# Rotary half-swap of the first layer's early query and key tiles moved from TensorE matmuls to SBUF-to-SBUF DMAs

A Trainium2 kernel in raw Bass, reviewed for correctness before it was run.

## The reference

~~~python
import jax
import jax.numpy as jnp
from jax import lax
import numpy as np
D_MODEL = 1024
BATCH = 1
SEQ = 256
DEPTH = 2
CTX_LEN = 256
GRID_W = 64
N_MOD = 9
NORM_EPS = 1e-6
D_FF = 2816
ATTN_HEADS = 8
ATTN_KV_HEADS = 2
ATTN_GROUP = ATTN_HEADS // ATTN_KV_HEADS
ATTN_HEAD_DIM = 128
WINDOW = 128
ATTN_BLOCK = 128
ROPE_THETA = 10000.0
GLA_HEADS = 4
GLA_KEY_DIM = 128
GLA_VALUE_DIM = 256
GLA_GATE_RANK = 16
GLA_GATE_TEMP = 16.0
GLA_CHUNK = 64
ATTN_Q_W = ATTN_HEADS * ATTN_HEAD_DIM
ATTN_KV_W = ATTN_KV_HEADS * ATTN_HEAD_DIM
GLA_K_W = GLA_HEADS * GLA_KEY_DIM
GLA_V_W = GLA_HEADS * GLA_VALUE_DIM
CTX_SIDE_COLS = (ATTN_KV_W, ATTN_KV_W, GLA_K_W, GLA_V_W, GLA_GATE_RANK, GLA_GATE_RANK)
QUERY_SIDE_COLS = (ATTN_Q_W, GLA_K_W, GLA_V_W, D_MODEL, D_MODEL)
N_CTX_SIDE = sum(CTX_SIDE_COLS)
IN_COLS = N_CTX_SIDE + sum(QUERY_SIDE_COLS)
kernel_name = 'hybrid_flow_backbone_block'
def split_cols(z, sizes):
    idx = [int(i) for i in np.cumsum(sizes)[:-1]]
    return jnp.split(z, idx, axis=-1)
def flip_time(t):
    return jnp.flip(t, axis=1)
def rmsnorm(x, w):
    x32 = x.astype(jnp.float32)
    y = x32 * lax.rsqrt(jnp.mean(x32 * x32, axis=-1, keepdims=True) + NORM_EPS)
    return (y * w.astype(jnp.float32)).astype(x.dtype)
def adaln(cond, w, b):
    m = (cond @ w + b)[..., None, :]
    return jnp.split(m, N_MOD, axis=-1)
def modulate(h, shift, scale):
    return h * (1 + scale) + shift
def swiglu(h, w13, w2):
    up, gate = jnp.split(h @ w13, 2, axis=-1)
    return (jax.nn.silu(gate) * up) @ w2
def axial_rope_tables(n_tokens):
    rows = n_tokens // GRID_W
    row = jnp.repeat(jnp.arange(rows), GRID_W).astype(jnp.float32)
    col = jnp.tile(jnp.arange(GRID_W), rows).astype(jnp.float32)
    half = ATTN_HEAD_DIM // 2
    inv_freq = ROPE_THETA ** (-jnp.arange(0, half, 2, dtype=jnp.float32) / half)
    ang_r = row[:, None] * inv_freq[None, :]
    ang_c = col[:, None] * inv_freq[None, :]
    return (jnp.cos(ang_r), jnp.sin(ang_r), jnp.cos(ang_c), jnp.sin(ang_c))
def rotate_pairs(x, cos, sin):
    x1, x2 = jnp.split(x.astype(jnp.float32), 2, axis=-1)
    cos = cos[:, None, :]
    sin = sin[:, None, :]
    return jnp.concatenate([x1 * cos - x2 * sin, x1 * sin + x2 * cos], axis=-1)
def axial_rope(x, tabs):
    cos_r, sin_r, cos_c, sin_c = tabs
    x_row, x_col = jnp.split(x, 2, axis=-1)
    return jnp.concatenate([rotate_pairs(x_row, cos_r, sin_r), rotate_pairs(x_col, cos_c, sin_c)], axis=-1).astype(x.dtype)
def window_attention(q, k, v, kc, vc, sink):
    B, S = q.shape[:2]
    L = kc.shape[1]
    nb = S // ATTN_BLOCK
    scale = ATTN_HEAD_DIM ** -0.5
    qb = q.reshape(B, nb, ATTN_BLOCK, ATTN_KV_HEADS, ATTN_GROUP, ATTN_HEAD_DIM)
    def band(t):
        tp = jnp.pad(t, ((0, 0), (ATTN_BLOCK, ATTN_BLOCK), (0, 0), (0, 0)))
        tp = tp.reshape(B, nb + 2, ATTN_BLOCK, ATTN_KV_HEADS, ATTN_HEAD_DIM)
        return jnp.concatenate([tp[:, :-2], tp[:, 1:-1], tp[:, 2:]], axis=2)
    kw, vw = band(k), band(v)
    qi = jnp.arange(ATTN_BLOCK)[:, None]
    kj = jnp.arange(3 * ATTN_BLOCK)[None, :] - ATTN_BLOCK
    key_pos = jnp.arange(nb)[:, None, None] * ATTN_BLOCK + kj[None]
    mask = (jnp.abs(kj - qi) <= WINDOW)[None] & (key_pos >= 0) & (key_pos < S)
    s_win = jnp.einsum('bnqhgd,bnkhd->bnhgqk', qb, kw).astype(jnp.float32) * scale
    s_win = jnp.where(mask[None, :, None, None], s_win, -jnp.inf)
    s_ctx = jnp.einsum('bnqhgd,blhd->bnhgql', qb, kc).astype(jnp.float32) * scale
    s_sink = jnp.broadcast_to(sink.reshape(ATTN_KV_HEADS, ATTN_GROUP, 1, 1).astype(jnp.float32), s_ctx.shape[:-1] + (1,))
    p = jax.nn.softmax(jnp.concatenate([s_win, s_ctx, s_sink], axis=-1), axis=-1).astype(v.dtype)
    p_win = p[..., :3 * ATTN_BLOCK]
    p_ctx = p[..., 3 * ATTN_BLOCK:3 * ATTN_BLOCK + L]
    o = jnp.einsum('bnhgqk,bnkhd->bnqhgd', p_win, vw) + jnp.einsum('bnhgql,blhd->bnqhgd', p_ctx, vc)
    return o.reshape(B, S, ATTN_Q_W)
def context_attention(qc, kc, vc, sink):
    B, L = qc.shape[:2]
    scale = ATTN_HEAD_DIM ** -0.5
    qg = qc.reshape(B, L, ATTN_KV_HEADS, ATTN_GROUP, ATTN_HEAD_DIM)
    s = jnp.einsum('blhgd,bmhd->bhglm', qg, kc).astype(jnp.float32) * scale
    s_sink = jnp.broadcast_to(sink.reshape(ATTN_KV_HEADS, ATTN_GROUP, 1, 1).astype(jnp.float32), s.shape[:-1] + (1,))
    p = jax.nn.softmax(jnp.concatenate([s, s_sink], axis=-1), axis=-1).astype(vc.dtype)
    o = jnp.einsum('bhglm,bmhd->blhgd', p[..., :L], vc)
    return o.reshape(B, L, ATTN_Q_W)
def gla_log_decay(lowrank, w, b):
    B, T = lowrank.shape[:2]
    logit = (lowrank @ w + b).astype(jnp.float32)
    return (jax.nn.log_sigmoid(logit) / GLA_GATE_TEMP).reshape(B, T, GLA_HEADS, GLA_KEY_DIM)
def gla_chunk_scan(q, k, v, g, s0):
    B, T, H, dk = q.shape
    dv = v.shape[-1]
    nc = T // GLA_CHUNK
    out_dtype = v.dtype
    def chunks(t):
        return jnp.moveaxis(t.astype(jnp.float32).reshape(B, nc, GLA_CHUNK, H, t.shape[-1]), 1, 0)
    causal = jnp.tril(jnp.ones((GLA_CHUNK, GLA_CHUNK), dtype=bool))
    def step(s, inp):
        qc, kc, vc, gc = inp
        b = jnp.cumsum(gc, axis=1)
        o_inter = jnp.einsum('bchd,bhde->bche', qc * jnp.exp(b), s)
        diff = b[:, :, None] - b[:, None, :]
        decay = jnp.exp(jnp.where(causal[None, :, :, None, None], diff, -jnp.inf))
        a = jnp.einsum('bijhd,bjhd->bhij', qc[:, :, None] * decay, kc)
        o_intra = jnp.einsum('bhij,bjhe->bihe', a, vc)
        b_last = b[:, -1]
        s_new = jnp.exp(b_last)[..., None] * s + jnp.einsum('bchd,bche->bhde', kc * jnp.exp(b_last[:, None] - b), vc)
        return s_new, o_inter + o_intra
    s_final, o = lax.scan(step, s0.astype(jnp.float32), (chunks(q), chunks(k), chunks(v), chunks(g)))
    o = jnp.moveaxis(o, 0, 1).reshape(B, T, H, dv).astype(out_dtype)
    return o, s_final
def gla_final_state(k, v, g):
    k = k.astype(jnp.float32)
    v = v.astype(jnp.float32)
    b = jnp.cumsum(g.astype(jnp.float32), axis=1)
    w = jnp.exp(b[:, -1:] - b)
    return jnp.einsum('bthd,bthe->bhde', k * w, v)
def gla_output(o, r, w):
    B, T = r.shape[:2]
    return rmsnorm(o, w).reshape(B, T, GLA_V_W) * jax.nn.silu(r)
def merge_branches(y_attn, y_gla, gate_a, gate_g, w_ba, w_bg, w_out):
    return (jax.nn.sigmoid(gate_a) * (y_attn @ w_ba) + jax.nn.sigmoid(gate_g) * (y_gla @ w_bg)) @ w_out
def mixer(h, hc, w_in, q_norm_w, k_norm_w, sink, gw_f, gb_f, gw_b, gb_b, gla_norm_w, w_ba, w_bg, w_out, tabs, need_ctx_out):
    B, S, _ = h.shape
    L = hc.shape[1]
    ak, av, gk, gv, glr_f, glr_b, aq, gq, gr, gate_a, gate_g = split_cols(h @ w_in, CTX_SIDE_COLS + QUERY_SIDE_COLS)
    akc, avc, gkc, gvc, glrc_f, glrc_b = split_cols(hc @ w_in[:, :N_CTX_SIDE], CTX_SIDE_COLS)
    q = axial_rope(rmsnorm(aq.reshape(B, S, ATTN_HEADS, ATTN_HEAD_DIM), q_norm_w), tabs)
    k = axial_rope(rmsnorm(ak.reshape(B, S, ATTN_KV_HEADS, ATTN_HEAD_DIM), k_norm_w), tabs)
    v = av.reshape(B, S, ATTN_KV_HEADS, ATTN_HEAD_DIM)
    kc = rmsnorm(akc.reshape(B, L, ATTN_KV_HEADS, ATTN_HEAD_DIM), k_norm_w)
    vc = avc.reshape(B, L, ATTN_KV_HEADS, ATTN_HEAD_DIM)
    y_attn = window_attention(q, k, v, kc, vc, sink)
    gla_scale = GLA_KEY_DIM ** -0.5
    qg = gq.reshape(B, S, GLA_HEADS, GLA_KEY_DIM) * gla_scale
    kg = gk.reshape(B, S, GLA_HEADS, GLA_KEY_DIM)
    vg = gv.reshape(B, S, GLA_HEADS, GLA_VALUE_DIM)
    g_f = gla_log_decay(glr_f, gw_f, gb_f)
    g_b = gla_log_decay(glr_b, gw_b, gb_b)
    kgc = gkc.reshape(B, L, GLA_HEADS, GLA_KEY_DIM)
    vgc = gvc.reshape(B, L, GLA_HEADS, GLA_VALUE_DIM)
    gc_f = gla_log_decay(glrc_f, gw_f, gb_f)
    gc_b = gla_log_decay(glrc_b, gw_b, gb_b)
    if need_ctx_out:
        aqc, gqc, grc, gate_ac, gate_gc = split_cols(hc @ w_in[:, N_CTX_SIDE:], QUERY_SIDE_COLS)
        qc = rmsnorm(aqc.reshape(B, L, ATTN_HEADS, ATTN_HEAD_DIM), q_norm_w)
        yc_attn = context_attention(qc, kc, vc, sink)
        qgc = gqc.reshape(B, L, GLA_HEADS, GLA_KEY_DIM) * gla_scale
        zero = jnp.zeros((B, GLA_HEADS, GLA_KEY_DIM, GLA_VALUE_DIM), jnp.float32)
        oc_f, s_f = gla_chunk_scan(qgc, kgc, vgc, gc_f, zero)
        oc_b, s_b = gla_chunk_scan(flip_time(qgc), flip_time(kgc), flip_time(vgc), flip_time(gc_b), zero)
        yc_gla = gla_output(oc_f + flip_time(oc_b), grc, gla_norm_w)
        yc = merge_branches(yc_attn, yc_gla, gate_ac, gate_gc, w_ba, w_bg, w_out)
    else:
        s_f = gla_final_state(kgc, vgc, gc_f)
        s_b = gla_final_state(flip_time(kgc), flip_time(vgc), flip_time(gc_b))
        yc = None
    o_f, _ = gla_chunk_scan(qg, kg, vg, g_f, s_f)
    o_b, _ = gla_chunk_scan(flip_time(qg), flip_time(kg), flip_time(vg), flip_time(g_b), s_b)
    y_gla = gla_output(o_f + flip_time(o_b), gr, gla_norm_w)
    y = merge_branches(y_attn, y_gla, gate_a, gate_g, w_ba, w_bg, w_out)
    return y, yc
def setup_inputs(seed: int = 0) -> dict:
    key = jax.random.key(seed)
    ks = jax.random.split(key, 24)
    f32 = jnp.float32
    def nrm(k, shape, scale):
        return jax.random.normal(k, shape, f32) * scale
    return {
        'x': nrm(ks[0], (BATCH, SEQ, D_MODEL), 1.0),
        'c': nrm(ks[1], (BATCH, D_MODEL), 1.0),
        'ctx': nrm(ks[2], (BATCH, CTX_LEN, D_MODEL), 1.0),
        'c_ctx': nrm(ks[3], (D_MODEL,), 1.0),
        'w_mod': nrm(ks[4], (DEPTH, D_MODEL, N_MOD * D_MODEL), 0.5 * D_MODEL ** -0.5),
        'b_mod': nrm(ks[5], (DEPTH, N_MOD * D_MODEL), 0.02),
        'norm_w': 1.0 + nrm(ks[6], (DEPTH, 3, D_MODEL), 0.02),
        'ffn1_w13': nrm(ks[7], (DEPTH, D_MODEL, 2 * D_FF), D_MODEL ** -0.5),
        'ffn1_w2': nrm(ks[8], (DEPTH, D_FF, D_MODEL), D_FF ** -0.5),
        'ffn2_w13': nrm(ks[9], (DEPTH, D_MODEL, 2 * D_FF), D_MODEL ** -0.5),
        'ffn2_w2': nrm(ks[10], (DEPTH, D_FF, D_MODEL), D_FF ** -0.5),
        'w_in': nrm(ks[11], (DEPTH, D_MODEL, IN_COLS), D_MODEL ** -0.5),
        'q_norm_w': 1.0 + nrm(ks[12], (DEPTH, ATTN_HEAD_DIM), 0.02),
        'k_norm_w': 1.0 + nrm(ks[13], (DEPTH, ATTN_HEAD_DIM), 0.02),
        'attn_sink': nrm(ks[14], (DEPTH, ATTN_HEADS), 0.5),
        'gla_gate_w_fwd': nrm(ks[15], (DEPTH, GLA_GATE_RANK, GLA_K_W), GLA_GATE_RANK ** -0.5),
        'gla_gate_b_fwd': nrm(ks[16], (DEPTH, GLA_K_W), 0.1),
        'gla_gate_w_bwd': nrm(ks[17], (DEPTH, GLA_GATE_RANK, GLA_K_W), GLA_GATE_RANK ** -0.5),
        'gla_gate_b_bwd': nrm(ks[18], (DEPTH, GLA_K_W), 0.1),
        'gla_norm_w': 1.0 + nrm(ks[19], (DEPTH, GLA_VALUE_DIM), 0.02),
        'w_branch_attn': nrm(ks[20], (DEPTH, ATTN_Q_W, D_MODEL), ATTN_Q_W ** -0.5),
        'w_branch_gla': nrm(ks[21], (DEPTH, GLA_V_W, D_MODEL), GLA_V_W ** -0.5),
        'w_out': nrm(ks[22], (DEPTH, D_MODEL, D_MODEL), D_MODEL ** -0.5),
    }
def reference(x, c, ctx, c_ctx, w_mod, b_mod, norm_w, ffn1_w13, ffn1_w2, ffn2_w13, ffn2_w2, w_in, q_norm_w, k_norm_w, attn_sink, gla_gate_w_fwd, gla_gate_b_fwd, gla_gate_w_bwd, gla_gate_b_bwd, gla_norm_w, w_branch_attn, w_branch_gla, w_out):
    tabs = axial_rope_tables(x.shape[1])
    cond = jax.nn.silu(c)
    cond_ctx = jax.nn.silu(c_ctx)
    xc = ctx
    for l in range(DEPTH):
        last = l == DEPTH - 1
        m = adaln(cond, w_mod[l], b_mod[l])
        mc = adaln(cond_ctx, w_mod[l], b_mod[l])
        x = x + 0.5 * m[2] * swiglu(modulate(rmsnorm(x, norm_w[l, 0]), m[0], m[1]), ffn1_w13[l], ffn1_w2[l])
        xc = xc + 0.5 * mc[2] * swiglu(modulate(rmsnorm(xc, norm_w[l, 0]), mc[0], mc[1]), ffn1_w13[l], ffn1_w2[l])
        h = modulate(rmsnorm(x, norm_w[l, 1]), m[3], m[4])
        hc = modulate(rmsnorm(xc, norm_w[l, 1]), mc[3], mc[4])
        y, yc = mixer(h, hc, w_in[l], q_norm_w[l], k_norm_w[l], attn_sink[l],
                      gla_gate_w_fwd[l], gla_gate_b_fwd[l], gla_gate_w_bwd[l], gla_gate_b_bwd[l],
                      gla_norm_w[l], w_branch_attn[l], w_branch_gla[l], w_out[l], tabs, not last)
        x = x + m[5] * y
        x = x + 0.5 * m[8] * swiglu(modulate(rmsnorm(x, norm_w[l, 2]), m[6], m[7]), ffn2_w13[l], ffn2_w2[l])
        if not last:
            xc = xc + mc[5] * yc
            xc = xc + 0.5 * mc[8] * swiglu(modulate(rmsnorm(xc, norm_w[l, 2]), mc[6], mc[7]), ffn2_w13[l], ffn2_w2[l])
    return x
_drawn_inputs = setup_inputs
def setup_inputs(seed=0):
    import zlib
    import numpy as np
    out = dict(_drawn_inputs(seed))
    spreads = {}
    factors = {'norm_w': 6.308,
     'q_norm_w': 8.0,
     'k_norm_w': 8.0,
     'attn_sink': 8.0,
     'gla_gate_w_fwd': 2.927,
     'gla_gate_b_fwd': 8.0,
     'gla_gate_w_bwd': 2.771,
     'gla_gate_b_bwd': 8.0,
     'gla_norm_w': 8.0}
    for name, (base, spread) in spreads.items():
        noise = np.random.default_rng([zlib.crc32(name.encode()), seed]).standard_normal(out[name].shape)
        drawn = base * np.exp(spread * noise) if base else spread * noise
        out[name] = jnp.asarray(drawn.astype(out[name].dtype))
    for name, factor in factors.items():
        out[name] = (out[name] * factor).astype(out[name].dtype)
    return out
~~~

## The kernel before

This version passed the check below.

Parts that the change does not touch are left out, as marked.

~~~python
from contextlib import ExitStack
import numpy as np
import concourse.bass as bass
import concourse.mybir as mybir
F32 = mybir.dt.float32
F32R = mybir.dt.float32r
U8 = mybir.dt.uint8
ALU = mybir.AluOpType
ACT = mybir.ActivationFunctionType
AX = mybir.AxisListType
P = 128
D = 1024
LN_EXP = "natural_log_exp_and_others"
KT = D // P
S = 256
T2 = 2 * S
NTB = T2 // P
DEPTH = 2
N_MOD = 9
EPS = 1e-6
D_FF = 2816
FT = D_FF // P
GROUPS = FT // 2
HEADS = 8
KVH = 2
GRP = HEADS // KVH
SCALE = P ** -0.5
GH = 4
DV = 256
RANK = 16
TEMP = 16.0
UW = 256
UN = KT * UW
COL = dict(ak=0, av=256, gk=512, gv=1024, lr=2048, aq=2080, gq=3104, gr=3616, ga=4640, gg=5664)
LEVELS = [64, 32, 16, 8, 4, 2, 1]
MW = 2048
MOD_Q = 4
MOD_M = 32
MODS = DEPTH * N_MOD
FIRST_MODS = MW // D
MODS_IN_FFN = [(2, 6), (8, 4), (12, 5), (17, 1)]
LAST_MOD = MODS - 1
X_ONLY = N_MOD + 5
# ... lines 44 to 62 left out
START = schedule()
N_UNITS = START["end"]
MOD_STEPS = [(3, 2, 3, 3, 2, 3, 2) + (3, 3, 2, 3, 2, 3, 2) + (3, 2, 3, 3, 2, 3, 2),
# ... lines 66 to 80 left out
def hybrid_backbone(nc, a, out):
    ctx = ExitStack()
    with ctx:
        def sb(name, shape, dt=F32, stack=ctx):
            return stack.enter_context(nc.sbuf_tensor(name, shape, dt))
        def sem(name):
            return ctx.enter_context(nc.semaphore(name))
        PS = ctx.enter_context(nc.psum_tensor("PS", [P, 8, 512], F32))
# ... lines 89 to 92 left out
        WH = sb("WH", [P, 2, UN], F32R)
        WL = sb("WL", [P, 2, UN], F32R)
# ... lines 95 to 99 left out
        Q_NORM, K_NORM, BIAS_F, BIAS_B, GLA_NORM = 0, 2, 4, 12, 20
# ... lines 101 to 105 left out
        ropeC = sb("ropeC", [P, S])
        ropeS = sb("ropeS", [P, S])
        amask = sb("amask", [P, 2, P])
        lmask = sb("lmask", [P, len(LEVELS), P], U8)
# ... lines 110 to 132 left out
        with ExitStack() as r:
            actH = sb("actH", [P, KT, T2], F32R, stack=r)
            actL = sb("actL", [P, KT, T2], F32R, stack=r)
            with ExitStack() as r2:
# ... lines 137 to 144 left out
                qrs = sb("qrs", [P, 2, T2], stack=r2)
                qn = sb("qn", [P, 2, T2], stack=r2)
                qt = sb("qt", [P, 2, 2, S], stack=r2)
                gw_raw = sb("gw_raw", [2 * RANK, 2, GH * P], stack=r2)
            with ExitStack() as r2:
# ... lines 150 to 155 left out
                with ExitStack() as r3:
# ... lines 157 to 162 left out
                    A = mrow
# ... lines 164 to 207 left out
        mod_t = sem("mod_t")
        coefg_ready = sem("coefg_ready")
        mod_done = sem("mod_done")
        coef_ready = sem("coef_ready")
        sq_done = sem("sq_done")
        sq_add = sem("sq_add")
        sq_add_c = sem("sq_add_c")
        ss_done = sem("ss_done")
        ln_done = sem("ln_done")
        rstd_done = sem("rstd_done")
        xn_done = sem("xn_done")
        h_hi = sem("h_hi")
        h_ready = sem("h_ready")
        silu_done = sem("silu_done")
        gated_a = sem("gated_a")
        gated_b = sem("gated_b")
        gate_in = [sem("gate_in0"), sem("gate_in1")]
        hid_hi = sem("hid_hi")
        hid_lo = sem("hid_lo")
        v_hi = sem("v_hi")
        v_ready = sem("v_ready")
        qk_sq = sem("qk_sq")
        qk_ss = sem("qk_ss")
        qk_ln = sem("qk_ln")
        qk_rs = sem("qk_rs")
        qk_n = sem("qk_n")
        qk_swap = sem("qk_swap")
        qk_parts = sem("qk_parts")
        qk_rot = sem("qk_rot")
        qk_hi = sem("qk_hi")
        qk_ready = sem("qk_ready")
        at_score = sem("at_score")
        at_masked = sem("at_masked")
        at_max = sem("at_max")
        at_negmax = sem("at_negmax")
        ident_in = sem("ident_in")
        lmask_in = sem("lmask_in")
        lmask_ready = sem("lmask_ready")
        at_nm = sem("at_nm")
        at_exp = sem("at_exp")
        at_den = sem("at_den")
        at_rden = sem("at_rden")
        at_prob = sem("at_prob")
        at_t = sem("at_t")
        at_pth = sem("at_pth")
        at_ptl = sem("at_ptl")
        at_out = sem("at_out")
        at_yh = sem("at_yh")
        at_yl = sem("at_yl")
        ga_raw = sem("ga_raw")
        gg_raw = sem("gg_raw")
        sig_done = sem("sig_done")
        br_part = sem("br_part")
        br_done = sem("br_done")
        m_hi = sem("m_hi")
# ... lines 263 to 287 left out
        o_rs = sem("o_rs")
        on_ready = sem("on_ready")
        ot_done = sem("ot_done")
        yg_f = sem("yg_f")
        yg_hi = sem("yg_hi")
        yg_ready = sem("yg_ready")
        out_t = sem("out_t")
        out_ready = sem("out_ready")
        win_d = [a["w_in"][l].rearrange("(k p) c -> p k c", p=P) for l in range(DEPTH)]
        w13_d = [a[w][l].rearrange("(k p) c -> p k c", p=P) for l in range(DEPTH) for w in ("ffn1_w13", "ffn2_w13")]
        w2_d = [a[w][l].rearrange("(k p) c -> p k c", p=P) for l in range(DEPTH) for w in ("ffn1_w2", "ffn2_w2")]
        wba_d = [a["w_branch_attn"][l].rearrange("(k p) c -> p k c", p=P) for l in range(DEPTH)]
        wbg_d = [a["w_branch_gla"][l].rearrange("(k p) c -> p k c", p=P) for l in range(DEPTH)]
        wout_d = [a["w_out"][l].rearrange("(k p) c -> p k c", p=P) for l in range(DEPTH)]
        def half(t, par, e, rows):
            if rows:
                return t[:, par, e * UN // 2:(e + 1) * UN // 2]
            return t[:, par, :].rearrange("p (k e c) -> p e k c", k=KT, e=2)[:, e]
        def tokens(k):
            return T2 if k < 3 else S
        def ffn_norm(k):
            return 3 * (k // 2) + 2 * (k % 2)
        def qtokens(l):
            return T2 if l == 0 else S
        SETS = [[(kv, 2 * c + e) for c in range(qtokens(l) // S) for kv in range(KVH) for e in range(2)] for l in range(DEPTH)]
        set0 = [0, len(SETS[0])]
        tile0 = 10
        def keys(qb):
            return (0, NTB) if qb < 2 else (S, 2)
        def blocks0(l, i):
            return sum(keys(qb)[1] for m in range(l) for _, qb in SETS[m]) + sum(keys(qb)[1] for _, qb in SETS[l][:i])
        MODS_FOR_NORM = [N_MOD * (n // 3) + 3 * (n % 3) + 2 for n in range(3 * DEPTH)]
        MODS_FOR_GATE = [m + 1 for m in MODS_FOR_NORM]
        SLOT = [None, (1, 0), (1, S), (0, 0), (0, S), (1, 0), (1, S), (0, S)]
        SLOT_FREE = [None, 0, 0, 1, 1, 2, 3, 5]
        def level_buf(l, i):
            if l == 0:
                return dq[:, i % 2, :, :]
            b, at = SLOT[i]
            return dq[:, b, :, at:at + S]
        def first_buf(kt):
            return (mraw, mfirst_a, mfirst_b, mfirst_b)[kt // 2][:, kt % 2 + (2 if kt // 2 == 3 else 0), :]
        def first_view(kt, part):
            return first_buf(kt).rearrange("p (v e c) -> p e v c", v=2, e=2)[:, part]
        def spare(at):
            return below_sq[:, at:at + 4, S:T2]
        x_tok = [spare(4), spare(8)]
        gate_row, bias_row = spare(12), spare(16)
        def mod_buf(p):
            return mraw[:, 0, p % 2 * D:(p % 2 + 1) * D]
        gate = mraw[:].rearrange("p a b -> p (a b)").rearrange("p (k t) -> p k t", k=KT)
        GATE_STEPS = [[[(3, 0, KT)], [(4, 0, 4)], [(4, 4, KT)], [(5, 0, 3)], [(5, 3, KT)], [(6, 0, KT)], [(7, 0, KT)], []],
                      [[(3, 0, KT), (4, 0, KT)]] + [[(t, 0, KT)] for t in (5, 6, 7)]]
        LR_SET = [5, 2]
        LR_BANK = 2
# ... lines 343 to 348 left out
        ADDED = 6
        FULL = [KT, 0, 6, 0, 0, 0, 0]
        WAIT_C = [None, 4, 6, 4, 4, None]
# ... lines 352 to 358 left out
        def half_at(n, kt, c):
            return sum(len(halves(m)) for m in range(n)) + halves(n).index((kt, c)) + 1
        def adds_c(n):
            return (ADDED - 1) * (n - n // 3)
        def norm_at(n, kt, c):
            return KT * (2 * n + c) + kt + 1
        HALF = KT // 2
# ... lines 366 to 371 left out
        PAIR_OF = {START[("ffn_in", k)] + f: (f % 2, GROUPS * k + f // 2 + 1) for k in range(2 * DEPTH) for f in range(FT)}
        block = ctx.enter_context(nc.Block())
        @block.sync
        def _(sp):
# ... lines 376 to 412 left out
            sp.dma_start(negsink[:], a["attn_sink"].rearrange("l h -> (l h)").partition_broadcast(P)).then_inc(sink_in, 16)
            for dst, name in ((swap, "c_swap"), (ropeC, "c_cos"), (ropeS, "c_sin"), (amask, "c_amask")):
                sp.dma_start(dst[:], a[name]).then_inc(const_in, 16)
            def load_gates(l):
# ... lines 417 to 419 left out
            for k in range(2 * DEPTH):
                l = k // 2
                if k % 2 == 1:
                    n = START[("attn_proj", l)]
                    cols = [COL["av"], COL["ak"]] + [COL["aq"] + j * UW for j in range(4)]
                    for j, c in enumerate(cols):
                        load(n + j, win_d[l][:, :, c:c + UW])
                        if j == 3:
# ... lines 428 to 480 left out
        def _(pool):
# ... lines 482 to 484 left out
            def diffs(l, q):
                T = qtokens(l)
# ... lines 487 to 523 left out
        def _(act):
# ... lines 525 to 532 left out
            def prep(n, rows=False, only=None):
# ... lines 534 to 538 left out
                for e in range(2) if only is None else (only,):
                    if e and n in PAIR_OF:
                        f, count = PAIR_OF[n]
                        act.wait_ge(gate_in[f], 16 * count)
# ... lines 543 to 552 left out
            def norm(n):
# ... lines 554 to 598 left out
                for kt in range(KT):
                    high(kt, 0)
                    if n and two and kt == 0:
                        square(n, WAIT_C[n], 1)
                if not two:
                    prep(second)
                    return
# ... lines 606 to 614 left out
            def ffn(k):
# ... lines 616 to 618 left out
                for i in range(GROUPS):
# ... lines 620 to 626 left out
                    prep(u + 2, rows=i == GROUPS - 1)
                    if k == 3 and i in (1, 2):
                        act.wait_ge(out_t, i)
                        nc.scalar.copy(x_tok[i - 1], PS[:, 2 + 2 * i:4 + 2 * i, :].rearrange("p a (b c) -> p (a b) c", b=2)).then_inc(xtok_done, 1)
# ... lines 631 to 635 left out
                for g in range(GROUPS):
                    prep(n + g + 1, rows=g < GROUPS - 1)
            def qk_tiles(l, j):
                return [(tile0 * l + 2 * (j - 1) + e, T2 if j == 1 else qtokens(l)) for e in range(2)]
            def attn_proj(l):
                n = START[("attn_proj", l)]
                act.wait_ge(half_done, 2 * (n + 1))
                for b in (0, 2):
                    nc.scalar.copy(vH[:, b:b + 2, :], PS[:, 2 * b:2 * b + 2, 0:UW]).then_inc(v_hi, 1)
                def squares(j):
                    act.wait_ge(half_done, 2 * (n + j + 1))
                    for e, (t, T) in enumerate(qk_tiles(l, j)):
                        if t >= 2:
                            act.wait_ge(qk_ss, t - 1)
                        nc.scalar.activation(qsq[:, e, 0:T], PS[:, 2 * (j % 3) + e, 0:T], ACT.Square).then_inc(qk_sq, 1)
                def rsq(j):
                    for e, (t, T) in enumerate(qk_tiles(l, j)):
                        act.wait_ge(qk_ss, t + 1)
                        if t >= 2:
                            act.wait_ge(qk_n, t - 1)
                        nc.scalar.activation(qrs[:, e, 0:T], PS[:, 6 + e, 0:T], ACT.Ln, bias=epsc[:, 0:1], scale=1.0 / P).then_inc(qk_ln, 1)
                    for e, (t, T) in enumerate(qk_tiles(l, j)):
                        act.wait_ge(qk_ln, t + 1)
                        nc.scalar.activation(qrs[:, e, 0:T], qrs[:, e, 0:T], ACT.Exp, scale=-0.5).then_inc(qk_rs, 1)
                def split(j):
                    for e, (t, T) in enumerate(qk_tiles(l, j)):
                        act.wait_ge(qk_rot, t + 1)
                        dst = kH[:, e, 0:T] if j == 1 else actH[:, 2 * (j - 2) + e, 0:T]
                        nc.scalar.copy(dst, qn[:, e, 0:T]).then_inc(qk_hi, 1)
                for j in range(1, 6):
                    prep(n + j + 1)
                    squares(j)
                    if j > 1:
                        rsq(j - 1)
                    if j > 2:
                        split(j - 2)
                prep(n + 7)
                gate_copy(l, 0, 0)
                rsq(5)
                split(4)
                exps(l, 0)
                gate_copy(l, 1, 7)
                split(5)
                prep(n + 8)
                gate_copy(l, 2, 6)
            def gate_copy(l, t, bank):
                T = qtokens(l)
                act.wait_ge(half_done, 2 * START[("gate_a", l)] + t + 1)
                if t == 0:
                    act.wait_ge(mod_sum, sum(MODS_IN_FFN[2 * l]) - FIRST_MODS)
                nc.scalar.copy(gate[:, t, 0:T], PS[:, bank, 0:T]).then_inc(ga_raw, 1)
            def exps(l, i):
                A0, (kv, qb) = set0[l], SETS[l][i]
                k0, nkb = keys(qb)
                if A0 + i:
                    act.wait_ge(at_t, blocks0(l, i))
                for e in range(2):
                    act.wait_ge(at_nm, 2 * (A0 + i) + e + 1)
# ... lines 694 to 697 left out
            def attention(l):
# ... lines 699 to 704 left out
                def result(i):
                    kv, qb = sets[i]
                    act.wait_ge(at_out, A0 + i + 1)
                    nc.scalar.copy(actH[:, GRP * kv:GRP * (kv + 1), qb * P:(qb + 1) * P],
                                   PS[:, 6, :].rearrange("p (g q) -> p g q", g=GRP)).then_inc(at_yh, 1)
                for i, (kv, qb) in enumerate(sets):
                    k0, nkb = keys(qb)
                    ended = [t for t, _, end in GATE_STEPS[l][i] if end == KT]
# ... lines 713 to 742 left out
            def sigmoids(l, first, raw_copies):
                T = qtokens(l)
# ... lines 745 to 748 left out
            def branch_g(l):
                T = qtokens(l)
# ... lines 751 to 853 left out
            def gla(l):
# ... lines 855 to 857 left out
                for pr in range(2):
                    for z in range(2):
                        T = T2 if z == 0 else qtokens(l)
# ... lines 861 to 896 left out
        def _(dve):
# ... lines 898 to 946 left out
            def first_coefs(part):
# ... lines 948 to 950 left out
                nc.vector.scalar_tensor_tensor(coefA[:, own, :], mod[:, KT + part * HALF:KT + (part + 1) * HALF, :], 1.0, nw,
                                               ALU.add, ALU.mult).then_inc(coef_ready, 1)
            def first_scaled(c, k0, k1):
                own = slice(c * S, (c + 1) * S)
                dve.wait_ge(ss_done, c + 1)
                dve.wait_ge(rstd_done, c + 1)
                for kt in range(k0, k1):
                    nc.vector.tensor_tensor(sq[:, kt, own], xT[:, kt, own], rstd[:, own], ALU.mult).then_inc(xr_done, 1)
            def first_norm(c, part, also=None):
                own = slice(c * S, (c + 1) * S)
                dve.wait_ge(coef_ready, part + 1)
                dve.wait_ge(xr_done, FIRST_SCALED[part][c])
                def whole(kt):
                    nc.vector.tensor_scalar(sq[:, kt, own], sq[:, kt, own], coefA[:, kt, c:c + 1], mod[:, kt, c:c + 1],
                                            ALU.mult, ALU.add).then_inc(xn_done, 1)
                def low(kt):
                    dve.wait_ge(h_hi, first_at(kt, c))
# ... lines 968 to 975 left out
            FIRST_SCALED = [[KT, KT + HALF], [2 * KT, 2 * KT]]
# ... lines 977 to 1015 left out
            def norm_coefs(n):
                l, j = divmod(n, 3)
                dve.wait_ge(mod_done, MODS_FOR_NORM[n])
                nw = nwT[:, n * KT:(n + 1) * KT].unsqueeze(2).to_broadcast([P, KT, 2])
                nc.vector.scalar_tensor_tensor(coefA[:], modcol(l, 3 * j + 1), 1.0, nw, ALU.add, ALU.mult).then_inc(coef_ready, 1)
            def norm(n):
                l, j = divmod(n, 3)
                second, two = next_units(n)[1], norm_tokens(n) == T2
                shift = modcol(l, 3 * j)
                def scaled(kt, c):
                    own = slice(c * S, (c + 1) * S)
                    nc.vector.scalar_tensor_tensor(sq[:, kt, own], xT[:, kt, own], coefA[:, kt, c:c + 1], rstd[:, own],
                                                   ALU.mult, ALU.mult).then_inc(xn_done, 1)
                def low(kt, c):
                    own = slice(c * S, (c + 1) * S)
# ... lines 1031 to 1035 left out
                for kt in range(KT):
                    scaled(kt, 0)
                    if kt:
                        low(kt - 1, 0)
                    elif n and two:
                        residual(n, WAIT_C[n], 1)
                low(KT - 1, 0)
                if not two:
                    prep(second)
                    return
# ... lines 1046 to 1056 left out
            def gate_coefs(n):
                l, j = divmod(n, 3)
                dve.wait_ge(mod_done, MODS_FOR_GATE[n])
                nc.vector.tensor_scalar(coefG[:], modcol(l, 3 * j + 2), 1.0 if j == 1 else 0.5, None, ALU.mult).then_inc(coefg_ready, 1)
            def residual(n, kt, c):
                m = n - 1
# ... lines 1063 to 1079 left out
                nc.vector.scalar_tensor_tensor(xT[:, kt, own], PS[:, kt, own], coefG[:, kt, c:c + 1], xT[:, kt, own],
                                               ALU.mult, ALU.add).then_inc(x_ready, 1)
            def add_squares(n, kt, c=None):
                at = (ADDED - 1) * (n - 1) + kt - 1
# ... lines 1084 to 1088 left out
            def ffn(k):
                T, g0 = tokens(k), GROUPS * k
                n, steps, ends = START[("ffn_in", k)], mod_steps(k), mod_ends(k)
                def late(f):
                    return f % 2 == 1 and len(steps.get(f, ())) > 1
                def mod_step(v, kt):
                    if kt < KT:
# ... lines 1096 to 1098 left out
                def mods(f):
                    some = steps.get(f, ())
                    for v, kt in some[:-1] if late(f) else some:
                        mod_step(v, kt)
                    if f - 1 in ends and k < 3:
                        mod_columns(ends[f - 1])
                    elif f - 1 in ends:
                        mod_row_gate()
                for i in range(GROUPS):
# ... lines 1108 to 1111 left out
                    dve.wait_ge(silu_done, 2 * g + 1)
                    nc.vector.tensor_tensor(sg[:, 0, 0:T], sg[:, 0, 0:T], PS[:, 2, 0:T], ALU.mult).then_inc(gated_a, 1)
                    prep(u + 2, rows=i == GROUPS - 1)
                    mods(2 * i + 1)
                    dve.wait_ge(silu_done, 2 * g + 2)
                    nc.vector.tensor_tensor(sg[:, 1, 0:T], sg[:, 1, 0:T], PS[:, 3, 0:T], ALU.mult).then_inc(gated_b, 1)
                    if late(2 * i + 1):
                        mod_step(*steps[2 * i + 1][-1])
# ... lines 1120 to 1128 left out
                norm_coefs(m)
                for kt in range(KT):
                    residual(m, kt, 0)
                    if kt < 2:
                        prep(n + GROUPS, only=kt)
                    elif kt <= ADDED:
                        add_squares(m, kt - 1, 0)
                for kt in range(WAIT_C[m]):
                    residual(m, kt, 1)
            def qk_tiles(l, j):
                return [(tile0 * l + 2 * (j - 1) + e, T2 if j == 1 else qtokens(l)) for e in range(2)]
            def attn_proj(l):
                n = START[("attn_proj", l)]
                for b in (0, 2):
                    dve.wait_ge(v_hi, 2 * l + b // 2 + 1)
                    nc.vector.tensor_tensor(vL[:, b:b + 2, :], PS[:, 2 * b:2 * b + 2, 0:UW], vH[:, b:b + 2, :].bitcast(F32),
                                            ALU.subtract).then_inc(v_ready, 1)
                def normed(j):
                    for e, (t, T) in enumerate(qk_tiles(l, j)):
                        dve.wait_ge(qk_rs, t + 1)
                        if t >= 2:
                            dve.wait_ge(qk_ready, t - 1)
                        w = vecT[:, K_NORM + l:K_NORM + l + 1] if j == 1 else vecT[:, Q_NORM + l:Q_NORM + l + 1]
                        nc.vector.scalar_tensor_tensor(qn[:, e, 0:T], PS[:, 2 * (j % 3) + e, 0:T], w, qrs[:, e, 0:T],
                                                       ALU.mult, ALU.mult).then_inc(qk_n, 1)
                def rotate(j):
                    for e, (t, T) in enumerate(qk_tiles(l, j)):
                        dve.wait_ge(qk_swap, t + 1)
                        nc.vector.tensor_tensor(qt[:, e, 0, :], qn[:, e, 0:S], ropeC[:], ALU.mult)
                        nc.vector.tensor_tensor(qt[:, e, 1, :], PS[:, 2 * (j % 3) + e, 0:S], ropeS[:], ALU.mult).then_inc(qk_parts, 1)
                    for e, (t, T) in enumerate(qk_tiles(l, j)):
                        dve.wait_ge(qk_parts, t + 1)
                        nc.vector.tensor_tensor(qn[:, e, 0:S], qt[:, e, 0, :], qt[:, e, 1, :], ALU.add).then_inc(qk_rot, 1)
                def low(j):
                    for e, (t, T) in enumerate(qk_tiles(l, j)):
                        dve.wait_ge(qk_hi, t + 1)
                        hi = kH[:, e, 0:T] if j == 1 else actH[:, 2 * (j - 2) + e, 0:T]
                        lo = kL[:, e, 0:T] if j == 1 else actL[:, 2 * (j - 2) + e, 0:T]
                        nc.vector.tensor_tensor(lo, qn[:, e, 0:T], hi.bitcast(F32), ALU.subtract).then_inc(qk_ready, 1)
                for j in range(1, 6):
                    prep(n + j + 1)
                    if j > 2:
                        rotate(j - 2)
                        low(j - 2)
                    if j > 1:
                        normed(j - 1)
                prep(n + 7)
                rotate(4)
                low(4)
                normed(5)
                maxima(l, 0)
                rotate(5)
                scale(l, 0)
                low(5)
                prep(n + 8)
            def maxima(l, i):
                A0, (kv, qb) = set0[l], SETS[l][i]
                k0, nkb = keys(qb)
                for e in range(2):
                    done, two = 2 * (A0 + i) + e, slice(2 * e, 2 * e + 2)
                    dve.wait_ge(at_score, done + 1)
                    if qb < 2:
                        other = PS[:, two, (1 - qb) * P:(2 - qb) * P]
                        nc.vector.tensor_tensor(other, other, amask[:, qb:qb + 1, :].to_broadcast([P, 2, P]), ALU.add).then_inc(at_masked, 1)
                        dve.wait_ge(at_masked, 2 * masked(l, i) + e + 1)
                    nc.vector.tensor_reduce(small[:, two], PS[:, two, 0:nkb * P], AX.X, ALU.max).then_inc(at_max, 1)
                    dve.wait_ge(at_max, done + 1)
                    at = HEADS * l + GRP * kv + 2 * e
                    ns = negsink[:, at:at + 2]
                    nc.vector.scalar_tensor_tensor(small[:, 8 + 2 * e:10 + 2 * e], small[:, two], -SCALE, ns, ALU.mult, ALU.min).then_inc(at_negmax, 1)
                    dve.wait_ge(at_negmax, done + 1)
                    nc.vector.tensor_tensor(small[:, 12 + 2 * e:14 + 2 * e], small[:, 8 + 2 * e:10 + 2 * e], ns, ALU.subtract).then_inc(at_nm, 1)
            def masked(l, i):
                return sum(qb < 2 for s in SETS[:l] for _, qb in s) + sum(qb < 2 for _, qb in SETS[l][:i])
            def scale(l, i):
                A0, (kv, qb) = set0[l], SETS[l][i]
                k0, nkb = keys(qb)
                for e in range(2):
# ... lines 1207 to 1212 left out
                    for g in (2 * e, 2 * e + 1):
                        ins = nc.vector.tensor_scalar(prob[:, g, 0:nkb * P], prob[:, g, 0:nkb * P], small[:, 28 + g:29 + g], None, ALU.mult)
                    ins.then_inc(at_prob, 1)
            def attention(l):
# ... lines 1217 to 1222 left out
                def result(i):
# ... lines 1224 to 1226 left out
                    nc.vector.tensor_tensor(actL[:, heads, cols], PS[:, 6, :].rearrange("p (g q) -> p g q", g=GRP),
                                            actH[:, heads, cols].bitcast(F32), ALU.subtract).then_inc(at_yl, 1)
                for i, (kv, qb) in enumerate(sets):
                    k0, nkb = keys(qb)
                    if i:
# ... lines 1232 to 1255 left out
            def branch_g(l):
                T = qtokens(l)
# ... lines 1258 to 1261 left out
                for t in range(KT):
                    dve.wait_ge(half_done, 2 * n + t + 1)
                    dve.wait_ge(sig_done, 8 * l + 4 + t // 2 + 1)
                    if KT * l + t > 1:
                        dve.wait_ge(br_done, 2 * KT * l + KT + t - 1 if t > 1 else 2 * KT * l)
                    nc.vector.tensor_tensor(mpart[:, t % 2, 0:T], gate[:, t, 0:T], PS[:, t, 0:T], ALU.mult).then_inc(br_part, 1)
                    dve.wait_ge(br_part, KT * l + t + 1)
                    nc.vector.tensor_tensor(merged[:, t, 0:T], merged[:, t, 0:T], mpart[:, t % 2, 0:T], ALU.add).then_inc(br_done, 1)
                    if t:
                        low(t - 1)
                    if t % 2 and t < 6:
                        prep(n + t // 2 + 2)
                low(KT - 1)
# ... lines 1275 to 1291 left out
            def gla_head(l, h, n):
# ... lines 1293 to 1298 left out
                kk = gkq[:, pr, 0:1, :].to_broadcast([P, 2, T2])
                nc.vector.tensor_tensor(dq[:, 0, :, :], dq[:, 0, :, :], kk, ALU.mult).then_inc(lv_prod, 1)
                def keep(i):
                    dve.wait_ge(lv_mm, 8 * q + i + 1)
# ... lines 1303 to 1307 left out
                def state(which):
# ... lines 1309 to 1315 left out
                    nc.vector.scalar_tensor_tensor(st[:, which, :], st[:, which - 1, :], dec[:, d, blk:blk + 1], src,
                                                   ALU.mult, ALU.add).then_inc(st_step, 1)
                def level_prod(i):
                    dve.wait_ge(lv_exp, c + i + 1)
                    nc.vector.tensor_tensor(level_buf(l, i), level_buf(l, i), gkq[:, pr, :, 0:T], ALU.mult).then_inc(lv_prod, 1)
                def states(s):
                    if s == 0:
# ... lines 1323 to 1327 left out
                def branch_a(j):
# ... lines 1329 to 1332 left out
                    dve.wait_ge(sig_done, 8 * l + 4)
                    nc.vector.tensor_tensor(merged[:, t, 0:T], gate[:, t, 0:T], PS[:, 2 + j % 2, 0:T], ALU.mult).then_inc(br_done, 1)
                level_prod(1)
                dve.wait_ge(diag_ready, q + 1)
# ... lines 1337 to 1368 left out
                qq = gkq[:, pr, 1:2, 0:T].to_broadcast([P, 2, T])
                nc.vector.tensor_tensor(dq[:, 0, :, 0:T], dq[:, 0, :, 0:T], qq, ALU.mult).then_inc(lv_prod, 1)
                branch_a(2)
                keep(7)
# ... lines 1373 to 1394 left out
                for e in range(2):
                    w = vecT[:, GLA_NORM + 2 * l + e:GLA_NORM + 2 * l + e + 1]
                    nc.vector.scalar_tensor_tensor(sgr[:, pr, e, 0:T], PS[:, 6 + e, 0:T], w, sgr[:, pr, e, 0:T], ALU.mult, ALU.mult).then_inc(yg_f, 1)
                if h:
                    yg_low(h)
# ... lines 1400 to 1451 left out
            for b in range(4):
# ... lines 1453 to 1455 left out
                nc.vector.scalar_tensor_tensor(o, PS[:, 4 + b, :].rearrange("p (q c) -> p q c", q=2), 0.5, gate_row[:, q:q + 2, :],
                                               ALU.mult, ALU.mult).then_inc(gated_y, 1)
                dve.wait_ge(gated_y, b + 1)
                nc.vector.tensor_tensor(o, o, x_tok[tok][:, q:q + 2, :], ALU.add).then_inc(out_ready, 1)
        @block.tensor
        def _(pe):
# ... lines 1462 to 1546 left out
            FIRST_PIECES = [(), range(0, 2), range(2, 4), range(4, 8)]
# ... lines 1548 to 1631 left out
            def ffn(k):
# ... lines 1633 to 1638 left out
                for f in range(2, FT):
                    pe.wait_ge((gated_a, gated_b)[f % 2], g0 + f // 2)
                    steps = [nothing] * 7
                    if f - 1 in ends and k < 3:
                        steps[5] = lambda: mod_total(ends[f - 1])
                    elif f - 1 in ends:
# ... lines 1645 to 1678 left out
                for e in range(2):
                    pe.wait_ge(lo_ready, 2 * n + e + 1)
                    for m in (6, 7):
                        down(0, e, m)
                pe.wait_ge(mod_done, sum(MODS_IN_FFN[k]))
                for e in range(2):
                    for m in (4, 5):
# ... lines 1686 to 1709 left out
                for c in range(2):
                    for m in range(FULL[norm], KT):
                        if c:
                            pe.wait_ge(x_ready, half_at(norm, m, 0))
                        for e in range(2):
                            ins = down(g, e, m, c * S, (c + 1) * S)
                        if c and m == KT - 1:
                            ins.then_inc(half_done, 2)
                        else:
                            ins.then_inc(y_done, 1)
                        if c and m == 3:
                            sums(norm, 0)
            def qk_tiles(l, j):
                return [(tile0 * l + 2 * (j - 1) + e, T2 if j == 1 else qtokens(l)) for e in range(2)]
            def scores(l, i):
                A0, (kv, qb) = set0[l], SETS[l][i]
                k0, nkb = keys(qb)
                pe.wait_ge(qk_ready, tile0 * l + 2 + GRP * (kv + 1))
                if i == 0:
                    pe.wait_ge(qk_parts, tile0 * l + 8)
                    pe.wait_ge(ga_raw, KT * l + 1)
                else:
                    pe.wait_ge(at_exp, 2 * (A0 + i))
                kc = slice(k0, k0 + nkb * P)
                for g in range(GRP):
                    q = slice(qb * P, (qb + 1) * P)
                    ins = mm3(PS[:, g, 0:nkb * P], actH[:, GRP * kv + g, q], actL[:, GRP * kv + g, q],
                              kH[:, kv, kc], kL[:, kv, kc], True, True)
                    if g % 2:
                        ins.then_inc(at_score, 1)
            def attn_proj(l):
                n = START[("attn_proj", l)]
                if l == 0:
                    pe.wait_ge(const_in, 16 * 4)
                first_two(3 * l + 1, lambda u, kt, c, end: rows_step(u, kt, c, end), 2, 1)
                def qk_sums(j):
                    for e, (t, T) in enumerate(qk_tiles(l, j)):
                        pe.wait_ge(qk_sq, t + 1)
                        if t >= 2:
                            pe.wait_ge(qk_ln, t - 1)
                        mm(PS[:, 6 + e, 0:T], ones[:], qsq[:, e, 0:T], start=True, stop=True).then_inc(qk_ss, 1)
                def swaps(j):
                    for e, (t, T) in enumerate(qk_tiles(l, j)):
                        pe.wait_ge(qk_n, t + 1)
                        mm(PS[:, 2 * (j % 3) + e, 0:S], swap[:], qn[:, e, 0:S], start=True, stop=True).then_inc(qk_swap, 1)
                for j in range(2, 6):
                    if j == 2:
                        pe.wait_ge(v_ready, 2 * l + 2)
                    elif j > 3:
                        pe.wait_ge(qk_parts, tile0 * l + 2 * (j - 3))
                    unit_cols(n + j, 2 * (j % 3), hH, hL, qtokens(l))
                    if j > 2:
                        swaps(j - 2)
                    qk_sums(j - 1)
                pe.wait_ge(qk_parts, tile0 * l + 6)
                gate_cols(l, 0, 0)
                swaps(4)
                qk_sums(5)
                scores(l, 0)
                pe.wait_ge(qk_ln, tile0 * (l + 1))
                gate_cols(l, 1, 7, 0, KT // 2)
                swaps(5)
                gate_cols(l, 1, 7, KT // 2, KT)
                gate_cols(l, 2, 6)
            def gate_cols(l, t, bank, k0=0, k1=KT):
                tile_cols(START[("gate_a", l)] + t // 2, t % 2, bank, hH, hL, qtokens(l), k0, k1)
            def attention(l):
                A0, sets = set0[l], SETS[l]
                def turns(i, blocks):
                    for b in blocks:
                        if b >= 2:
                            pe.wait_ge(at_ptl, blocks0(l, i) + b - 1)
                        for g in range(GRP):
                            ins = nc.tensor.transpose(PS[:, 4 + b % 2, g * P:(g + 1) * P], prob[:, g, b * P:(b + 1) * P], ident[:])
                        ins.then_inc(at_t, 1)
                def values(i, blocks):
                    kv, qb = sets[i]
                    k0, nkb = keys(qb)
                    for b in blocks:
# ... lines 1789 to 1794 left out
                def gates(steps):
                    for t, a0, a1 in steps:
                        if a0 == 0:
                            pe.wait_ge(ga_raw, KT * l + t)
                        gate_cols(l, t, 7, a0, a1)
                for i, (kv, qb) in enumerate(sets):
                    nkb = keys(qb)[1]
                    pe.wait_ge(at_prob, 2 * (A0 + i) + 2)
                    if i == 0:
                        pe.wait_ge(qk_parts, tile0 * (l + 1))
                    turns(i, range(2))
                    if i + 1 < len(sets):
# ... lines 1807 to 1819 left out
                    values(i, range(nkb // 2))
                    if not last:
                        gates(GATE_STEPS[l][i][-1:])
                    elif nkb > 2:
# ... lines 1824 to 1835 left out
            def branch_g(l):
                T = qtokens(l)
# ... lines 1838 to 1969 left out
            def out_proj(l):
                T = qtokens(l)
# ... lines 1972 to 2014 left out
_INPUTS = ["x", "ctx", "w_mod", "b_mod", "norm_w", "ffn1_w13", "ffn1_w2", "ffn2_w13", "ffn2_w2", "w_in", "q_norm_w",
# ... lines 2016 to 2034 left out
def kernel(**inputs):
# ... lines 2036 to 2041 left out
    aps = {n: nc.dram_tensor(f"in_{n}", v.shape, mybir.dt.from_np(v.dtype), kind="ExternalInput").ap() for n, v in arrays.items()}
    out = nc.dram_tensor("out_x", (1, S, D), F32, kind="ExternalOutput").ap()
# ... lines 2044 to 2047 left out
~~~

## The change

The rotary embedding needs each head's 32-row halves exchanged, which the kernel did with a permutation matmul into PSUM. For layer 0 and projection units 1 to 3, four DMAs per tile issued from the scalar engine now copy the exchanged 32-partition blocks of `qn` into `qt[:, e, 1, :]`, and the vector engine multiplies them by `ropeS` in place. This takes those matmuls off TensorE. It also lets TensorE reuse the PSUM bank pair once `normed` has read it, so the wait becomes `qk_n` instead of `qk_parts`.

~~~diff
--- before.py
+++ after.py
@@ -231,8 +231,9 @@
         qk_ln = sem("qk_ln")
         qk_rs = sem("qk_rs")
         qk_n = sem("qk_n")
         qk_swap = sem("qk_swap")
+        qk_moved = sem("qk_moved")
         qk_parts = sem("qk_parts")
         qk_rot = sem("qk_rot")
         qk_hi = sem("qk_hi")
         qk_ready = sem("qk_ready")
@@ -311,8 +312,13 @@
             return T2 if l == 0 else S
         SETS = [[(kv, 2 * c + e) for c in range(qtokens(l) // S) for kv in range(KVH) for e in range(2)] for l in range(DEPTH)]
         set0 = [0, len(SETS[0])]
         tile0 = 10
+        MOVED = 4
+        def by_dma(l, j):
+            return l == 0 and j < MOVED
+        def swapped_before(l, j):
+            return sum(2 for m in range(l + 1) for i in range(1, j if m == l else 6) if not by_dma(m, i))
         def keys(qb):
             return (0, NTB) if qb < 2 else (S, 2)
         def blocks0(l, i):
             return sum(keys(qb)[1] for m in range(l) for _, qb in SETS[m]) + sum(keys(qb)[1] for _, qb in SETS[l][:i])
@@ -661,9 +667,18 @@
                     for e, (t, T) in enumerate(qk_tiles(l, j)):
                         act.wait_ge(qk_rot, t + 1)
                         dst = kH[:, e, 0:T] if j == 1 else actH[:, 2 * (j - 2) + e, 0:T]
                         nc.scalar.copy(dst, qn[:, e, 0:T]).then_inc(qk_hi, 1)
+                def move(j):
+                    for e, (t, T) in enumerate(qk_tiles(l, j)):
+                        act.wait_ge(qk_n, t + 1)
+                        if j > 1:
+                            act.wait_ge(qk_rot, t - 1)
+                        for to, fro in ((0, 1), (1, 0), (2, 3), (3, 2)):
+                            act.dma_start(qt[32 * to:32 * (to + 1), e, 1, :], qn[32 * fro:32 * (fro + 1), e, 0:S]).then_inc(qk_moved, 16)
                 for j in range(1, 6):
+                    if j > 2 and by_dma(l, j - 2):
+                        move(j - 2)
                     prep(n + j + 1)
                     squares(j)
                     if j > 1:
                         rsq(j - 1)
@@ -1152,11 +1167,16 @@
                         nc.vector.scalar_tensor_tensor(qn[:, e, 0:T], PS[:, 2 * (j % 3) + e, 0:T], w, qrs[:, e, 0:T],
                                                        ALU.mult, ALU.mult).then_inc(qk_n, 1)
                 def rotate(j):
                     for e, (t, T) in enumerate(qk_tiles(l, j)):
-                        dve.wait_ge(qk_swap, t + 1)
+                        if by_dma(l, j):
+                            dve.wait_ge(qk_moved, 64 * (t + 1))
+                            other = qt[:, e, 1, :]
+                        else:
+                            dve.wait_ge(qk_swap, swapped_before(l, j) + e + 1)
+                            other = PS[:, 2 * (j % 3) + e, 0:S]
                         nc.vector.tensor_tensor(qt[:, e, 0, :], qn[:, e, 0:S], ropeC[:], ALU.mult)
-                        nc.vector.tensor_tensor(qt[:, e, 1, :], PS[:, 2 * (j % 3) + e, 0:S], ropeS[:], ALU.mult).then_inc(qk_parts, 1)
+                        nc.vector.tensor_tensor(qt[:, e, 1, :], other, ropeS[:], ALU.mult).then_inc(qk_parts, 1)
                     for e, (t, T) in enumerate(qk_tiles(l, j)):
                         dve.wait_ge(qk_parts, t + 1)
                         nc.vector.tensor_tensor(qn[:, e, 0:S], qt[:, e, 0, :], qt[:, e, 1, :], ALU.add).then_inc(qk_rot, 1)
                 def low(j):
@@ -1755,11 +1775,11 @@
                 for j in range(2, 6):
                     if j == 2:
                         pe.wait_ge(v_ready, 2 * l + 2)
                     elif j > 3:
-                        pe.wait_ge(qk_parts, tile0 * l + 2 * (j - 3))
+                        pe.wait_ge(qk_n if by_dma(l, j - 3) else qk_parts, tile0 * l + 2 * (j - 3))
                     unit_cols(n + j, 2 * (j % 3), hH, hL, qtokens(l))
-                    if j > 2:
+                    if j > 2 and not by_dma(l, j - 2):
                         swaps(j - 2)
                     qk_sums(j - 1)
                 pe.wait_ge(qk_parts, tile0 * l + 6)
                 gate_cols(l, 0, 0)
~~~

## The check

The check is the build for the chip, then a run in the instruction-level simulator with its race detector on. The run must end, and the outputs must be finite and agree with the reference within bounds. The ways it can end:

A. it passes
B. a data race: two accesses to the same memory (SBUF, PSUM or DRAM) that nothing orders, a PSUM bank conflict among them
C. a semaphore race: a wait that different increments can meet, or an increment or clear that is not ordered with a wait and can change what the wait sees
D. deadlock or hang: instructions wait on each other for ever, whether the build finds the cycle, the simulator stops, or the run times out
E. NaN or inf turns up in an output or on the way
F. wrong values: finite, but they differ from the reference by more than the check allows
G. a read of memory that was never written or still holds another tile's data, or an access out of bounds
H. the build refuses the kernel: no space, an operand or instruction that the hardware rules do not allow, or a check of the builder such as low-precision accumulation
I. the chip stops the program with an error

## The review, before the run

**PSUM banks.** Unit j uses banks 2*(j%3) and the next one.
- At j=4 TensorE overwrites banks 2 and 3, last read by `normed(1)`. The wait is `qk_n >= 2`, which is both tiles of j=1.
- At j=5 it overwrites banks 4 and 5 after `qk_n >= 4`.
- `rotate` no longer reads PSUM for these tiles, so the weaker wait is enough.
- The `squares` reads of the same banks come earlier, through `qk_sq`.
- Bank 0 for `gate_cols(l, 0, 0)` still waits for `qk_parts >= 6`. Safe.

**`qk_swap` counts.** Layer 0 now swaps only j=4 and j=5, giving increments 1 to 4.
- `swapped_before(0, 4)` is 0 and `swapped_before(0, 5)` is 2.
- Layer 1 starts at 4, so its first waits are 5 and 6.
- These match TensorE's order. Safe.

**Deadlock.** `move(1)` stands at the start of ACT's j=3 trip and needs `qk_n` 1 and 2. DVE gives these at the end of its j=2 trip, after ACT's `rsq(1)` at j=2.
- `move(2)` needs `qk_n` 3 and 4 and `qk_rot` 1 and 2, all from DVE's j=3 trip. That trip needs only ACT's j=3 work.
- `move(3)` follows the same pattern.
- TensorE's `qk_parts >= 6` comes from `rotate(3)`, after `move(3)`. No cycle.

**Reuse of `qt[:, e, 1, :]`.** Before overwriting tile t-2's data, ACT waits for `qk_rot >= t - 1`, which is the increment on the add that read it. Safe. The first use follows `normed(1)`; aliasing with FFN buffers in omitted code could matter, but `qn` and `qrs` are rewritten just as early.

**`qn` overwritten by the add.** The adds for both tiles come after both `qk_moved` waits, so all eight copies of the pair have landed. Safe.

**Values.** The blocks (0,1),(1,0),(2,3),(3,2) are the 32-row exchange `rotate_pairs` needs. The sign must be in `ropeS`, not in the `swap` constant; the constants are not shown, but the name suggests a plain permutation. Shapes are [32, 256] float32 on both sides with no cast. The in-place multiply is elementwise on identical patterns.

**`qk_moved`, the least trusted place.** One semaphore serves every copy:

`act.dma_start(qt[32 * to:32 * (to + 1), e, 1, :], ...).then_inc(qk_moved, 16)`

The consumer waits per tile:

`dve.wait_ge(qk_moved, 64 * (t + 1))`

ACT issues four copies for e=0. It then waits only for `qk_n >= t + 1` and, for j>1, `qk_rot >= t - 1`, and issues four for e=1.
- `qk_n` for both tiles comes from `normed(j)`, before `rotate(j)` begins.
- For tile 3 the `qk_rot >= 2` wait refers to the previous pair.
- Nothing makes the e=1 copies wait for DVE's wait on the e=0 copies.

So eight DMAs worth 128 can be in flight when DVE waits for 64. Three finished copies of tile 0 plus one of tile 1 also make 64. DVE would then multiply a `qt[:, 0, 1, :]` that has one 32-partition block not yet landed. The same happens at 192 (tile 2) and 320 (tile 4). The e=1 waits at 128, 256 and 384 equal everything issued and are sound.

Issuing from one queue does not close this. The Trainium skill's "DMA: Bandwidth & Descriptors" says completion is not FIFO per issuing engine and asks for one semaphore per in-flight slot. The older code splits `gate_in` into two semaphores and waits for the full total on `const_in`. The change could pass only if the detector treats one queue's DMAs as finishing in order.

Chances: A 23%, B 10%, C 57%, D 2%, E 1%, F 4%, G 1%, H 1%, I 1%.

Forecast: C

## The result

The version failed with a semaphore race.

~~~text
SemaphoreRace: DVE (I-4669) waits for semaphore $185 qk_moved >= 64, which can be met by Activation (I-1632) (incremented it to 16), Activation (I-1633) (incremented it to 32), Activation (I-1634) (incremented it to 48), Activation (I-1635) (incremented it to 64) and also by Activation (I-1637) (incremented it to 80), Activation (I-1638) (incremented it to 96), Activation (I-1639) (incremented it to 112), Activation (I-1640) (incremented it to 128): on hardware the wait may pass after either.
~~~

## The repair

A later version passed the same check. Against the failing version:

~~~diff
--- before.py
+++ after.py
@@ -226,19 +226,19 @@
         hid_lo = sem("hid_lo")
         v_hi = sem("v_hi")
         v_ready = sem("v_ready")
         qk_sq = sem("qk_sq")
         qk_ss = sem("qk_ss")
         qk_ln = sem("qk_ln")
         qk_rs = sem("qk_rs")
         qk_n = sem("qk_n")
         qk_swap = sem("qk_swap")
-        qk_moved = sem("qk_moved")
+        qk_moved = [sem("qk_moved0"), sem("qk_moved1")]
         qk_parts = sem("qk_parts")
         qk_rot = sem("qk_rot")
         qk_hi = sem("qk_hi")
         qk_ready = sem("qk_ready")
         at_score = sem("at_score")
         at_masked = sem("at_masked")
         at_max = sem("at_max")
         at_negmax = sem("at_negmax")
         ident_in = sem("ident_in")
@@ -668,19 +668,19 @@
                         act.wait_ge(qk_rot, t + 1)
                         dst = kH[:, e, 0:T] if j == 1 else actH[:, 2 * (j - 2) + e, 0:T]
                         nc.scalar.copy(dst, qn[:, e, 0:T]).then_inc(qk_hi, 1)
                 def move(j):
                     for e, (t, T) in enumerate(qk_tiles(l, j)):
                         act.wait_ge(qk_n, t + 1)
                         if j > 1:
                             act.wait_ge(qk_rot, t - 1)
                         for to, fro in ((0, 1), (1, 0), (2, 3), (3, 2)):
-                            act.dma_start(qt[32 * to:32 * (to + 1), e, 1, :], qn[32 * fro:32 * (fro + 1), e, 0:S]).then_inc(qk_moved, 16)
+                            act.dma_start(qt[32 * to:32 * (to + 1), e, 1, :], qn[32 * fro:32 * (fro + 1), e, 0:S]).then_inc(qk_moved[e], 16)
                 for j in range(1, 6):
                     if j > 2 and by_dma(l, j - 2):
                         move(j - 2)
                     prep(n + j + 1)
                     squares(j)
                     if j > 1:
                         rsq(j - 1)
                     if j > 2:
                         split(j - 2)
@@ -1163,19 +1163,19 @@
                         dve.wait_ge(qk_rs, t + 1)
                         if t >= 2:
                             dve.wait_ge(qk_ready, t - 1)
                         w = vecT[:, K_NORM + l:K_NORM + l + 1] if j == 1 else vecT[:, Q_NORM + l:Q_NORM + l + 1]
                         nc.vector.scalar_tensor_tensor(qn[:, e, 0:T], PS[:, 2 * (j % 3) + e, 0:T], w, qrs[:, e, 0:T],
                                                        ALU.mult, ALU.mult).then_inc(qk_n, 1)
                 def rotate(j):
                     for e, (t, T) in enumerate(qk_tiles(l, j)):
                         if by_dma(l, j):
-                            dve.wait_ge(qk_moved, 64 * (t + 1))
+                            dve.wait_ge(qk_moved[e], 64 * j)
                             other = qt[:, e, 1, :]
                         else:
                             dve.wait_ge(qk_swap, swapped_before(l, j) + e + 1)
                             other = PS[:, 2 * (j % 3) + e, 0:S]
                         nc.vector.tensor_tensor(qt[:, e, 0, :], qn[:, e, 0:S], ropeC[:], ALU.mult)
                         nc.vector.tensor_tensor(qt[:, e, 1, :], other, ropeS[:], ALU.mult).then_inc(qk_parts, 1)
                     for e, (t, T) in enumerate(qk_tiles(l, j)):
                         dve.wait_ge(qk_parts, t + 1)
                         nc.vector.tensor_tensor(qn[:, e, 0:S], qt[:, e, 0, :], qt[:, e, 1, :], ALU.add).then_inc(qk_rot, 1)
~~~

## Why

**The lines at fault.** All copies of both tiles of a unit add to one semaphore:

`act.dma_start(qt[32 * to:32 * (to + 1), e, 1, :], qn[32 * fro:32 * (fro + 1), e, 0:S]).then_inc(qk_moved, 16)`

The consumer waits tile by tile on the running total:

`dve.wait_ge(qk_moved, 64 * (t + 1))`

**The arithmetic.** For layer 0 and j=1, `qk_tiles` gives t=0 for e=0 and t=1 for e=1. Each tile has four copies of 16, so tile 0 should bring the count to 64 and tile 1 to 128. The wait named in the message, `qk_moved >= 64`, has t=0, so it is the first wait in `rotate(1)`. The message lists four increments up to 64 and four more up to 128. These are the four copies of tile 0 and the four of tile 1.

**Why both groups can be in flight.** Between the two groups ACT executes only `act.wait_ge(qk_n, t + 1)`, because the `qk_rot` wait applies only for j>1. DVE raises `qk_n` for both tiles in `normed(1)`, during its j=2 trip. It reaches `rotate(1)` in its j=3 trip. Nothing DVE does after its wait for 64 is needed before ACT issues tile 1's copies. Eight copies may then be in flight, each on several DMA engines that finish independently. A count of 64 can be made from increments of both tiles, while part of a 32-partition block of tile 0 is still missing.

By the same count the waits for 192 (t=2) and 320 (t=4) are open too. For t=3, `qk_rot >= 2` is given by the previous unit's adds, so it does not separate t=3 from t=2. Only the first wait was reported. The waits for 128, 256 and 384 equal everything issued up to that point, since the next unit's copies, where there are any, wait for a `qk_rot` that comes after them.

**The repair.** Three lines work together:
- `qk_moved = [sem("qk_moved0"), sem("qk_moved1")]`
- `.then_inc(qk_moved[e], 16)`
- `dve.wait_ge(qk_moved[e], 64 * j)`

Each tile slot now has its own count: 64, 128 and 192 for j=1, 2 and 3. The existing line `act.wait_ge(qk_rot, t - 1)` finishes the argument. The next unit's copies into slot e need the add of the tile two earlier, and that add stands after DVE's waits for the earlier unit. When DVE waits for `64 * j` on slot e, the only copies that can still be outstanding on that semaphore are the four it wants, and all four are needed to reach the value.

This is a cure. The wait now means that all of that tile's blocks have landed. The failing diff and the repair differ in nothing else. The repaired version passed, so the weaker TensorE wait, `swapped_before`, the block order and the sign in `ropeS` played no part.

A smaller-looking change would make both tiles of a unit wait for the unit's full total, `64 * (t + 1)` with t of the second tile (not run). It would hold tile 0 back until tile 1's copies land.

**Not settled.** No run shows wrong numbers. How often the copies would finish in a harmful order is not shown.

## On a chip

It could do harm: the Trainium skill's "DMA: Bandwidth & Descriptors" says completion is not FIFO per issuing engine, and reports stale data on trn2 in one test program when two in-flight DMAs shared a semaphore. By the code, DVE could then multiply part of a block of `qt[:, 0, 1, :]` that has not landed, and the late copy could overwrite the product. No chip run of this kernel is shown.

## The review in hindsight

The review named the cause and chose the right letter. The deciding step was to ask what orders the e=1 copies against DVE's wait on the e=0 copies. It found that "`qk_n` for both tiles comes from `normed(j)`, before `rotate(j)` begins", so "eight DMAs worth 128 can be in flight when DVE waits for 64". The message gives exactly those two groups.

It also separated the unsound waits (64, 192, 320) from the sound ones (128, 256, 384), and did not take a single issuing queue as an ordering. Its remedy, one semaphore per in-flight slot, is the form the repair took. The other places it closed, such as PSUM reuse, `qk_swap` counts and the block exchange, are borne out by the repaired version, which left them as they were and passed.

## What to carry to other kernels

When several DMAs add to one semaphore, list for each wait every increment that can be issued before the waiter gets past it. If that total exceeds the waited value and nothing holds the extra copies back until the counted ones have landed, the wait does not say which transfers have landed, even when one engine issued them all. Give each in-flight slot its own semaphore, and check that the next use of the slot is held back by something the consumer does after its wait. A wait between two groups of copies does not help if it can pass while copies of the first group are still in flight and the consumer has not passed its wait for them.
